# A change to a kernel

A Trainium2 kernel in raw Bass for eight cores. Each change is traced through the code before it is run; then its result is given, and at the end why.

## The inputs

From the reference program:

~~~python
D_MODEL = 1024
BATCH = 8
SEQ = 2048
DEPTH = 1
CHUNK = 128
A_GROUPS = 8
A_GROUP_DIM = D_MODEL // A_GROUPS
A_WIDTH = A_GROUPS * A_GROUP_DIM
B_HEADS = 16
B_HEAD_DIM = D_MODEL // B_HEADS
B_WIDTH = B_HEADS * B_HEAD_DIM
DILATED_PATTERNS = ((128, 1), (512, 4), (2048, 16))
N_BRANCHES = 2
D_FF = 4 * D_MODEL
EPS = 1e-6
IN_SPLITS = (A_WIDTH, 2 * A_WIDTH, 2 * A_WIDTH + B_WIDTH, 2 * A_WIDTH + 2 * B_WIDTH,
             2 * A_WIDTH + 3 * B_WIDTH, 2 * A_WIDTH + 3 * B_WIDTH + D_MODEL)
IN_COLS = 2 * A_WIDTH + 3 * B_WIDTH + N_BRANCHES * D_MODEL
kernel_name = "hybrid_gmlp_dilated_alibi_block"
def setup_inputs(seed: int = 0) -> dict:
    key = jax.random.key(seed)
    ks = jax.random.split(key, 20)
    f32 = jnp.float32
    def nrm(k, shape, scale):
        return jax.random.normal(k, shape, f32) * scale
    def gain(k, n):
        return 1.0 + nrm(k, (DEPTH, n), 0.02)
    return {
        "x": nrm(ks[0], (BATCH, SEQ, D_MODEL), 1.0),
        "norm_mix_pre": gain(ks[1], D_MODEL),
        "w_in": nrm(ks[2], (DEPTH, D_MODEL, IN_COLS), D_MODEL ** -0.5),
        "b_gate": nrm(ks[3], (DEPTH, N_BRANCHES, D_MODEL), 0.02),
        "ln_v_g": gain(ks[4], A_WIDTH),
        "ln_v_b": nrm(ks[5], (DEPTH, A_WIDTH), 0.02),
        "w_s": nrm(ks[6], (DEPTH, A_GROUPS, CHUNK, CHUNK), 0.5 * CHUNK ** -0.5),
        "b_s": 1.0 + nrm(ks[7], (DEPTH, A_GROUPS, CHUNK), 0.02),
        "w_a_proj": nrm(ks[8], (DEPTH, A_WIDTH, D_MODEL), A_WIDTH ** -0.5),
        "w_b_proj": nrm(ks[9], (DEPTH, B_WIDTH, D_MODEL), B_WIDTH ** -0.5),
        "w_out": nrm(ks[10], (DEPTH, D_MODEL, D_MODEL), D_MODEL ** -0.5),
        "norm_mix_post": gain(ks[11], D_MODEL),
        "norm_ffn_pre": gain(ks[12], D_MODEL),
        "w_ff1": nrm(ks[13], (DEPTH, D_MODEL, D_FF), D_MODEL ** -0.5),
        "w_ff2": nrm(ks[14], (DEPTH, D_FF, D_MODEL), D_FF ** -0.5),
        "norm_ffn_post": gain(ks[15], D_MODEL),
    }
~~~

## The kernel

This version passes the check below.

~~~python
import math
from contextlib import ExitStack
import numpy as np
import ml_dtypes
import concourse.bass as bass
import concourse.mybir as mybir
from concourse.bass_utils import run_bass_kernel_spmd
F32 = mybir.dt.float32
BF16 = mybir.dt.bfloat16
AF = mybir.ActivationFunctionType
ALU = mybir.AluOpType
EPS = 1e-6
SEQ = 2048
DM = 1024
NCORES = 8
ROWT = True
class Sched:
    ENGS = ("pe", "act", "dve", "pool", "sp")
    def __init__(self, nc):
        self.nc = nc
        self.es = ExitStack()
        self.lists = {e: [] for e in self.ENGS}
        self.sem = {e: self.es.enter_context(nc.semaphore("s_" + e)) for e in self.ENGS}
        self.cnt = {e: 0 for e in self.ENGS}
        self.waited = {e: {} for e in self.ENGS}
        self.lastw = {}
        self.readers = {}
        self.dma_sems = {}
        self.dma_cnt = {}
    def _need(self, eng, dep):
        key, sem, val = dep
        if key == eng and eng == "pe":
            return
        w = self.waited[eng]
        if w.get(key, 0) >= val:
            return
        w[key] = val
        self.lists[eng].append(("wait", sem, val))
    def _deps(self, eng, reads, writes):
        for b in list(reads) + list(writes):
            d = self.lastw.get(b)
            if d is not None:
                self._need(eng, d)
        for b in writes:
            for d in self.readers.get(b, ()):
                self._need(eng, d)
    def _mark(self, tok, reads, writes):
        for b in writes:
            self.lastw[b] = tok
            self.readers[b] = []
        for b in reads:
            self.readers.setdefault(b, []).append(tok)
    def op(self, eng, fn, reads=(), writes=(), signal=True):
        self._deps(eng, reads, writes)
        if signal:
            self.cnt[eng] += 1
            self.lists[eng].append(("op", fn, self.sem[eng], 1))
            tok = (eng, self.sem[eng], self.cnt[eng])
        else:
            self.lists[eng].append(("op", fn, None, 0))
            tok = (eng, self.sem[eng], self.cnt[eng] + 1)
        self._mark(tok, reads, writes)
    def dma(self, queue, fn, chan, reads=(), writes=()):
        if chan not in self.dma_sems:
            self.dma_sems[chan] = self.es.enter_context(self.nc.semaphore("d_" + str(chan)))
            self.dma_cnt[chan] = 0
        self._deps(queue, reads, writes)
        self.dma_cnt[chan] += 16
        sem = self.dma_sems[chan]
        self.lists[queue].append(("op", fn, sem, 16))
        tok = ("dma_" + str(chan), sem, self.dma_cnt[chan])
        self._mark(tok, reads, writes)
    def alias(self, new, olds):
        for nk in new:
            toks = self.readers.setdefault(nk, [])
            for o in olds:
                d = self.lastw.get(o)
                if d is not None:
                    toks.append(d)
                toks += self.readers.get(o, [])
    def barrier(self):
        toks = [(e, self.sem[e], self.cnt[e]) for e in ("pe", "act", "dve", "pool") if self.cnt[e] > 0]
        toks += [("dma_" + str(c), self.dma_sems[c], self.dma_cnt[c]) for c in self.dma_sems]
        for e in self.ENGS:
            for t in toks:
                if t[0] != e:
                    self._need(e, t)
                elif e != "pe":
                    self._need(e, t)
    def emit(self):
        nc = self.nc
        lists = self.lists
        def replay(lst, e):
            for it in lst:
                if it[0] == "wait":
                    e.wait_ge(it[1], it[2])
                else:
                    ins = it[1](e)
                    if it[2] is not None:
                        ins.then_inc(it[2], it[3])
        with nc.Block() as block:
            @block.tensor
            def _(e):
                replay(lists["pe"], e)
            @block.scalar
            def _(e):
                replay(lists["act"], e)
            @block.vector
            def _(e):
                replay(lists["dve"], e)
            @block.gpsimd
            def _(e):
                replay(lists["pool"], e)
            @block.sync
            def _(e):
                replay(lists["sp"], e)
        self.es.close()
class Arena:
    def __init__(self, nc, off):
        self.nc = nc
        self.off = off
    def get(self, name, shape, dt):
        size = (2 if dt == BF16 else 4) * math.prod(shape[1:])
        off = (self.off + 31) // 32 * 32
        self.off = off + size
        return self.nc.alloc_sbuf_tensor_at("sb_" + name, list(shape), dt, offset=off)
def blkk(T, rows, p, blk):
    if p == 0:
        return T[rows, 128 * blk:128 * blk + 128]
    if p == 1:
        s = 512 * (blk % 4) + blk // 4
        return T[rows, s:s + 509:4]
    return T[rows, blk:SEQ:16]
def natural(T, w):
    return T[:, 512 * w:512 * w + 512].rearrange("p (a i r) -> p a r i", a=4, i=8)
def blkq(T, rows, p, blk, n=1):
    if p == 0:
        return T[rows, 128 * blk:128 * blk + 128 * n]
    if p == 1:
        c, b = blk // 4, blk % 4
        return T[rows, :].rearrange("p (b m c i) -> p b m c i", b=16, m=4, c=4)[:, 4 * b:4 * b + 4 * n, :, c, :]
    return T[rows, :].rearrange("p (b r i) -> p b r i", b=16, r=16)[:, :, blk, :]
def build_nc():
    nc = bass.Bass("TRN2", target_bir_lowering=False)
    def din(name, shape, dt=F32):
        return nc.dram_tensor(name, list(shape), dt, kind="ExternalInput").ap()
    x_d = din("x", [SEQ, DM])
    win_d = din("w_in", [56, 128, 1024])
    wa_d = din("w_a", [8, 128, 1024])
    wb_d = din("w_b", [8, 128, 1024])
    wo_d = din("w_o", [128, 8, 1024])
    w1_d = din("w_1", [8, 128, 4096])
    w2_d = din("w_2", [8, 128, 4096])
    wsT_d = din("wsT", [128, 8, 128])
    bs_d = din("b_s", [1, 1024])
    lgrow_d = din("ln_g_row", [1, 1024])
    lb_d = din("ln_b", [128, 8])
    bg_d = din("b_gate", [128, 16])
    gains_d = din("gains", [4, 1024])
    ident_d = din("ident", [128, 128], BF16)
    identf_d = din("identf", [128, 128])
    mask_d = din("mask", [128, 128])
    ones_d = din("onesf", [128, 128])
    eb_d = din("eb", [128, 80, 128], BF16)
    out_d = nc.dram_tensor("out", [SEQ, DM], F32, kind="ExternalOutput").ap()
    den_d = nc.dram_tensor("den_scr", [16, SEQ], F32).ap()
    rden_d = nc.dram_tensor("rden_scr", [16, SEQ], F32).ap()
    w1s_d = nc.dram_tensor("w1_bf", [8, 128, 4096], BF16).ap()
    w2s_d = nc.dram_tensor("w2_bf", [8, 128, 4096], BF16).ap()
    S = Sched(nc)
    top = ExitStack()
    psum = lambda n, w: top.enter_context(nc.psum_tensor(n, [128, w], F32))
    psA = [psum(f"pst{k}", 512) for k in range(2)]
    psS = [psum(f"pss{k}", 1024) for k in range(2)]
    psC = [psum(f"psc{k}", 512) for k in range(2)]
    ps = [psA[0][:, :], psA[1][:, :], psS[0][:, 0:512], psS[0][:, 512:1024], psS[1][:, 0:512], psS[1][:, 512:1024],
          psC[0][:, :], psC[1][:, :]]
    PK = [f"ps{k}" for k in range(8)]
    tp = Arena(nc, nc.sbuf_base)
    at = lambda name, off, shape, dt: nc.alloc_sbuf_tensor_at("sb_" + name, list(shape), dt, offset=off)
    ident = tp.get("ident", [128, 128], BF16)
    identf = tp.get("identf", [128, 128], F32)
    stat = tp.get("stat", [128, 64], F32)
    hT = tp.get("hT", [128, 8, SEQ], BF16)
    ybT = tp.get("ybT", [128, 8, SEQ], BF16)
    base = (tp.off + 63) // 64 * 64
    ssq = stat[:, 0:16]
    rstd = stat[:, 16:32]
    varall = stat[:, 32:48]
    rstdv = stat[:, 48:64]
    def conv_dma(dst, src, key):
        return lambda: S.dma("pool", lambda e: e.dma_start(out=dst, in_=src), "cv_" + key[0], reads=[], writes=[key[0] + "s"])
    conv = [conv_dma(w1s_d[i], w1_d[i], ("w1", i)) for i in range(8)] + [conv_dma(w2s_d[i], w2_d[i], ("w2", i)) for i in range(8)]
    S.dma("sp", lambda e: e.dma_start(out=ident[:], in_=ident_d[:, :]), "c0a", writes=["ident"])
    def mm(out, lhsT, rhs, start, stop, reads, writes, signal):
        S.op("pe", lambda e: e.matmul(out, lhsT=lhsT, rhs=rhs, start=start, stop=stop, skip_group_check=True),
             reads=reads, writes=writes, signal=signal)
    def wblk(d, blk):
        return d[blk].rearrange("p (k c) -> p k c", k=8)
    HT = [f"hT{i}" for i in range(16)]
    ar1 = Arena(nc, base)
    wqkv, QT, KT, vaug = [None] * 2, [None] * 2, [None] * 2, [None] * 2
    for d in range(2):
        wqkv[d] = ar1.get(f"wqkv{d}", [128, 8, 384], BF16)
        QT[d] = [ar1.get(f"QT{d}_{h}", [128, SEQ], BF16) for h in range(1 if ROWT else 2)]
        KT[d] = ar1.get(f"KT{d}", [128, SEQ], BF16)
        vaug[d] = ar1.get(f"vaug{d}", [128, 48, 192], BF16)
    VT = ar1.get("VT", [128, SEQ], BF16)
    EBh = [ar1.get(f"EBh{i}", [128, 10, 128], BF16) for i in range(2)]
    NET, NPT, LAG = 3, 5, 2
    Et = [ar1.get(f"Et{i}", [128, 1024], BF16) for i in range(NET)]
    PT = [ar1.get(f"PT{i}", [128, 1024], BF16) for i in range(NPT)]
    denbc = ar1.get("denbc", [128, SEQ], F32)
    dsm = ar1.get("dsm", [32, 128], F32)
    ov = ar1.off
    accs = [ar1.get(f"acc{i}", [128, SEQ], F32) for i in range(2)]
    PT2 = [ar1.get(f"PTs{i}", [128, 1024], BF16) for i in range(4)]
    assert ar1.off <= nc.sbuf_usable_end, (ar1.off, nc.sbuf_usable_end)
    AT_KEYS = ["VT", "denbc", "dsm", "acc0", "acc1"] + [f"{n}{i}" for n, c in (
        ("wqkv", 2), ("KT", 2), ("vaug", 2), ("EBh", 2), ("Et", NET), ("PT", NPT), ("PTs", 4)) for i in range(c)] + \
        [f"QT{i}_{h}" for i in range(2) for h in range(2)]
    ar0 = Arena(nc, ov)
    gbc = ar0.get("gbc", [128, DM], F32)
    xt = [ar0.get(f"xt{i}", [128, DM], F32) for i in range(3)]
    xn = [ar0.get(f"xn{i}", [128, DM], BF16) for i in range(3)]
    junk = ar0.get("junk", [128, DM], BF16)
    assert ar0.off <= ar1.off
    def wload(hp):
        d = hp % 2
        for j in (2, 1, 0):
            S.dma("pool", lambda e, j=j: e.dma_start(out=wqkv[d][:, :, 128 * j:128 * j + 128], in_=wblk(win_d, 16 + 8 * j + hp)),
                  f"wqkv{d}{j}", writes=[f"wqkv{d}{j}"])
    wload(0)
    S.dma("sp", lambda e: e.dma_start(out=gbc[:], in_=gains_d[0:1, :].partition_broadcast(128)), "c1", writes=["gbc"])
    def p1A(i):
        b = i % 3
        S.dma("sp", lambda e: e.dma_start(out=xt[b][:], in_=x_d[128 * i:128 * i + 128, :]), f"x{b}", writes=[f"xt{b}"])
        S.op("act", lambda e: e.activation(out=junk[:], in_=xt[b][:], func=AF.Square, accum_out=ssq[:, i:i + 1]),
             reads=[f"xt{b}"], writes=["junk", f"ssq{i}"])
        S.op("act", lambda e: e.activation(out=rstd[:, i:i + 1], in_=ssq[:, i:i + 1], func=AF.Ln, scale=1.0 / DM, bias=EPS),
             reads=[f"ssq{i}"], writes=[f"rstd{i}"])
        S.op("act", lambda e: e.activation(out=rstd[:, i:i + 1], in_=rstd[:, i:i + 1], func=AF.Exp, scale=-0.5),
             reads=[], writes=[f"rstd{i}"])
        S.op("dve", lambda e: e.scalar_tensor_tensor(out=xn[b][:], in0=xt[b][:], scalar=rstd[:, i:i + 1],
                                                     in1=gbc[:], op0=ALU.mult, op1=ALU.mult),
             reads=[f"xt{b}", f"rstd{i}", "gbc"], writes=[f"xn{b}"])
    def p1B(i):
        b = i % 3
        pk = 2 + i % 4
        pbf = ps[pk].bitcast(BF16)
        for kc in range(8):
            S.op("pe", lambda e, kc=kc: e.transpose(out=pbf[:, kc * 128:(kc + 1) * 128],
                                                    in_=xn[b][:, kc * 128:(kc + 1) * 128], identity=ident[:]),
                 reads=[f"xn{b}", "ident"], writes=[PK[pk]], signal=(kc == 7))
        o = hT[:, :, 128 * i:128 * i + 128]
        if i % 2:
            S.op("act", lambda e: e.activation(out=o, in_=pbf.rearrange("p (k t) -> p k t", k=8), func=AF.Copy),
                 reads=[], writes=[PK[pk], f"hT{i}"])
        else:
            S.op("dve", lambda e: e.tensor_copy(out=o, in_=pbf.rearrange("p (k t) -> p k t", k=8)),
                 reads=[], writes=[PK[pk], f"hT{i}"])
    pctr = [0]
    def proj(hp, j, w):
        d = hp % 2
        pk = pctr[0] % 2
        pctr[0] += 1
        for kc in range(8):
            mm(ps[pk], wqkv[d][:, kc, 128 * j:128 * j + 128], hT[:, kc, 512 * w:512 * w + 512], kc == 0, kc == 7,
               [f"wqkv{d}{j}"] + HT[4 * w:4 * w + 4], [PK[pk]], kc == 7)
        sl = slice(512 * w, 512 * w + 512)
        if j == 0:
            if ROWT:
                S.op("act", lambda e: e.activation(out=QT[d][0][:, sl], in_=ps[pk], func=AF.Copy, scale=0.125),
                     reads=[], writes=[PK[pk], f"QT{d}_0"])
            else:
                for h in range(2):
                    S.op("act", lambda e, h=h: e.activation(out=QT[d][h][64 * h:64 * h + 64, sl], in_=ps[pk][64 * h:64 * h + 64, :],
                                                            func=AF.Copy, scale=0.125), reads=[], writes=[PK[pk], f"QT{d}_{h}"])
        elif j == 1:
            S.op("dve", lambda e: e.tensor_copy(out=natural(KT[d], w), in_=ps[pk].rearrange("p (a r i) -> p a r i", a=4, r=16)), reads=[], writes=[PK[pk], f"KT{d}"])
        else:
            S.op("act", lambda e: e.activation(out=natural(VT, w), in_=ps[pk].rearrange("p (a r i) -> p a r i", a=4, r=16), func=AF.Copy), reads=[], writes=[PK[pk], "VT"])
    def vtr(hp, p, half):
        d = hp % 2
        pk = pctr[0] % 2
        pctr[0] += 1
        pbf = ps[pk].bitcast(BF16)
        for bi in range(8):
            blk = 8 * half + bi
            S.op("pe", lambda e, blk=blk, bi=bi: e.transpose(
                out=pbf[:, 128 * bi:128 * bi + 128], in_=blkk(VT, slice(0, 128), p, blk), identity=ident[:]),
                reads=["VT", "ident"], writes=[PK[pk]], signal=(bi == 7))
        b0 = 16 * p + 8 * half
        o = vaug[d][:, b0:b0 + 8, :].rearrange("p b (s c) -> p b s c", s=3)[:, :, 0:3:2, :]
        S.op("dve", lambda e: e.tensor_copy(out=o, in_=pbf.rearrange("p (a h d) -> p a h d", a=8, h=2)),
             reads=[], writes=[PK[pk], f"vaug{d}"])
    def prep_items(hp):
        its = [lambda: wload(hp)]
        its += [lambda w=w: proj(hp, 2, w) for w in range(4)]
        its += [lambda w=w: proj(hp, 1, w) for w in range(4)]
        its += [lambda p=p, half=half: vtr(hp, p, half) for p in range(3) for half in range(2)]
        its += [lambda w=w: proj(hp, 0, w) for w in range(4)]
        return its
    for i in range(2):
        S.op("pool", lambda e, i=i: e.memset(vaug[i][:, :, 64:128], 1.0), reads=[], writes=[f"vaug{i}"])
        if not ROWT:
            S.op("pool", lambda e, i=i: e.memset(QT[i][0][64:128, :], 0.0), reads=[], writes=[f"QT{i}_0"])
            S.op("pool", lambda e, i=i: e.memset(QT[i][1][0:64, :], 0.0), reads=[], writes=[f"QT{i}_1"])
    todo = []
    for i in range(18):
        if i < 16:
            p1A(i)
        if i >= 2:
            p1B(i - 2)
            if (i - 2) % 4 == 3:
                w = (i - 2) // 4
                todo += [lambda j=j, w=w: proj(0, j, w) for j in (2, 1, 0)]
            elif todo:
                todo.pop(0)()
    while todo:
        todo.pop(0)()
    for p in range(3):
        for half in range(2):
            vtr(0, p, half)
    S.alias(["acc0", "acc1"] + [f"PTs{i}" for i in range(4)],
            ["gbc", "junk"] + [f"xt{i}" for i in range(3)] + [f"xn{i}" for i in range(3)])
    for i in range(2):
        S.dma("sp", lambda e, i=i: e.dma_start(out=EBh[i][:], in_=eb_d[:, 10 * i:10 * i + 10, :]), f"ebh{i}", writes=[f"EBh{i}"])
    deferred = []
    gs = [0]
    def run_deferred(force=False):
        while deferred and (force or deferred[0][0] <= gs[0]):
            deferred.pop(0)[1]()
    def make_jobs():
        jobs = [dict(p=2, n=-1, g=g, parts=[(4 * g + a, 1, 128 * a) for a in range(4)]) for g in range(4)]
        for n in range(4):
            last = (4 * n + 3, 1, 0)
            if n == 0:
                jobs.append(dict(p=0, n=0, parts=[(0, 2, 0), (3, 1, 256)]))
                jobs.append(dict(p=0, n=0, parts=[(1, 2, 0), (2, 2, 256)]))
                jobs.append(dict(p=1, n=0, parts=[(4 * c, 1, 128 * c) for c in range(4)]))
            else:
                jobs.append(dict(p=0, n=n, parts=[last, (4 * n - 1, -1, 128), (4 * n, 2, 256)]))
                jobs.append(dict(p=0, n=n, parts=[(4 * n + 1, 2, 0), (4 * n + 2, 2, 256)]))
                for cc in range(2):
                    jobs.append(dict(p=1, n=n, parts=[x for a in range(2) for x in (
                        (4 * (2 * cc + a) + n, 1, 256 * a), (4 * (2 * cc + a) + n - 1, -1, 256 * a + 128))]))
        return jobs
    jobs = make_jobs()
    nj = len(jobs)
    jc = [0]
    for hp in range(8):
        d = hp % 2
        nxt = prep_items(hp + 1) if hp < 7 else []
        pv = []
        def emit_s(k, hp=hp, d=d):
            J = jobs[k]
            p = J["p"]
            g = jc[0]
            jc[0] += 1
            slot = g % 2
            sk = [PK[2 + 2 * slot], PK[3 + 2 * slot]]
            for i, (kb, nq, col) in enumerate(J["parts"]):
                q0, nn = (kb + 1, 1) if nq == -1 else (kb, nq)
                for h in range(2):
                    if ROWT:
                        lhs = blkk(KT[d], slice(64 * h, 64 * h + 64), p, kb)
                        rhs = blkq(QT[d][0], slice(64 * h, 64 * h + 64), p, q0, nn)
                    else:
                        lhs = blkk(KT[d], slice(0, 128), p, kb)
                        rhs = blkq(QT[d][h], slice(0, 128), p, q0, nn)
                    mm(psS[slot][:, 512 * h + col:512 * h + col + 128 * nn], lhs, rhs, i == 0, True,
                       [f"KT{d}", f"QT{d}_0" if ROWT else f"QT{d}_{h}"], sk, i == len(J["parts"]) - 1 and h == 1)
            W = max(c + 128 * abs(nq) for _, nq, c in J["parts"])
            e = Et[g % NET]
            ek = f"Et{g % NET}"
            pt, ptk = (PT2[J["g"]], f"PTs{J['g']}") if p == 2 else (PT[g % NPT], f"PT{g % NPT}")
            v3 = lambda T: T[:].rearrange("p (h c) -> p h c", h=2)
            if W == 512:
                S.op("act", lambda en: en.activation(out=e[:], in_=psS[slot][:], func=AF.Exp), reads=[], writes=sk + [ek])
            else:
                S.op("act", lambda en: en.activation(out=v3(e)[:, :, 0:W], in_=v3(psS[slot])[:, :, 0:W], func=AF.Exp),
                     reads=[], writes=sk + [ek])
            EB = EBh[d][:].rearrange("p (h e) q -> p h e q", h=2)
            rk = [ek, f"EBh{d}"]
            cur1 = EB[:, :, 2 * p, :]
            if p == 2 or (p == 1 and J["n"] == 0):
                for h in range(2):
                    S.op("dve", lambda en, h=h: en.tensor_tensor(
                        out=v3(pt)[:, h, :].rearrange("p (a q) -> p a q", q=128), in0=v3(e)[:, h, :].rearrange("p (a q) -> p a q", q=128),
                        in1=EB[:, h, 2 * p:2 * p + 1, :].broadcast_to([128, 4, 128]), op=ALU.mult), reads=rk, writes=[ptk])
            elif W == 512:
                for h in range(2):
                    eb2 = EB[:, h, 2 * p:2 * p + 2, :].rearrange("p a q -> p (a q)")
                    S.op("dve", lambda en, h=h, eb2=eb2: en.tensor_tensor(
                        out=v3(pt)[:, h, :].rearrange("p (a q) -> p a q", q=256), in0=v3(e)[:, h, :].rearrange("p (a q) -> p a q", q=256),
                        in1=eb2.unsqueeze(1).broadcast_to([128, 2, 256]), op=ALU.mult), reads=rk, writes=[ptk])
            else:
                S.op("dve", lambda en: en.tensor_tensor(
                    out=v3(pt)[:, :, 0:256].rearrange("p h (a q) -> p h a q", a=2), in0=v3(e)[:, :, 0:256].rearrange("p h (a q) -> p h a q", a=2),
                    in1=EB[:, :, 2 * p:2 * p + 2, :], op=ALU.mult), reads=rk, writes=[ptk])
                S.op("dve", lambda en: en.tensor_tensor(out=v3(pt)[:, :, 256:384], in0=v3(e)[:, :, 256:384], in1=cur1, op=ALU.mult),
                     reads=rk, writes=[ptk])
            J["pt"], J["ptk"] = pt, ptk
        def emit_pv(k, d=d, hp=hp):
            J = jobs[k]
            n = J["n"]
            first = k == 0 or jobs[k - 1]["n"] != n
            last = k == nj - 1 or jobs[k + 1]["n"] != n
            for h in range(2):
                ac, ack = psC[h], PK[6 + h]
                lw = lambda blk, h=h: vaug[d][:, blk, 64 * h:64 * h + 128]
                if first:
                    for r in range(16):
                        T = PT2[r // 4]
                        mm(ac[:].rearrange("p (a r i) -> p a r i", a=4, r=16)[:, :, r, :], lw(32 + r),
                           T[:, 512 * h + 128 * (r % 4) + 32 * n:512 * h + 128 * (r % 4) + 32 * n + 32], r == 0, False,
                           [f"vaug{d}", f"PTs{r // 4}"], [ack], False)
                np_ = len(J["parts"])
                for i, (kb, nq, col) in enumerate(J["parts"]):
                    q0, nn = (kb + 1, 1) if nq == -1 else (kb, nq)
                    if J["p"] == 0:
                        o = ac[:, 128 * (q0 - 4 * n):128 * (q0 - 4 * n) + 128 * nn]
                    else:
                        o = ac[:].rearrange("p (a m c i) -> p a m c i", a=4, m=4, c=4)[:, :, :, kb // 4, :]
                    mm(o, lw(16 * J["p"] + kb), J["pt"][:, 512 * h + col:512 * h + col + 128 * nn], False, True,
                       [f"vaug{d}", J["ptk"]], [ack], i == np_ - 1)
                if last:
                    o = accs[h][:, 512 * n:512 * n + 512]
                    if h == 0:
                        S.op("act", lambda e, o=o, ac=ac: e.activation(out=o, in_=ac[:], func=AF.Copy),
                             reads=[], writes=[ack, "acc0"])
                    else:
                        S.op("dve", lambda e, o=o, ac=ac: e.tensor_copy(out=o, in_=ac[:]), reads=[], writes=[ack, "acc1"])
            if k == nj - 1:
                def norm():
                    S.dma("sp", lambda e: e.dma_start(out=den_d[2 * hp:2 * hp + 1, :], in_=accs[0][64:65, :]), "den0", reads=["acc0"], writes=["dend"])
                    S.dma("sp", lambda e: e.dma_start(out=den_d[2 * hp + 1:2 * hp + 2, :], in_=accs[1][0:1, :]), "den1", reads=["acc1"], writes=["dend1"])
                    S.dma("sp", lambda e: e.dma_start(out=dsm[:], in_=den_d[2 * hp:2 * hp + 2].rearrange("h (a b) -> (h a) b", a=16)), "den2",
                          reads=["dend", "dend1"], writes=["dsm"])
                def norm2():
                    S.op("dve", lambda e: e.reciprocal(out=dsm[:], in_=dsm[:]), reads=[], writes=["dsm"])
                    S.dma("sp", lambda e: e.dma_start(out=rden_d[2 * hp:2 * hp + 2].rearrange("h (a b) -> (h a) b", a=16), in_=dsm[:]), "den3",
                          reads=["dsm"], writes=["rdend"])
                    for h in range(2):
                        S.dma("sp", lambda e, h=h: e.dma_start(out=denbc[64 * h:64 * h + 64, :],
                                                               in_=rden_d[2 * hp + h:2 * hp + h + 1, :].partition_broadcast(64)),
                              f"den4{h}", reads=["rdend"], writes=["denbc"])
                def fin(h, half):
                    def f():
                        r, c = slice(64 * h, 64 * h + 64), slice(1024 * half, 1024 * half + 1024)
                        S.op("dve", lambda e: e.tensor_tensor(out=ybT[r, hp, c], in0=accs[h][r, c], in1=denbc[r, c], op=ALU.mult),
                             reads=[f"acc{h}", "denbc"], writes=[f"yb{hp}"])
                    return f
                deferred.append((gs[0], norm))
                deferred.append((gs[0] + 3, norm2))
                for h in range(2):
                    for half in range(2):
                        deferred.append((gs[0] + 5 + h, fin(h, half)))
        ptr = 0
        for k in range(nj):
            emit_s(k)
            gs[0] += 1
            if nxt:
                nxt.pop(0)()
            run_deferred()
            while ptr < nj and ptr <= k - LAG and (ptr >= 4 or True):
                if jobs[ptr]["n"] >= 0:
                    emit_pv(ptr)
                ptr += 1
            if k % 8 == 5 and conv:
                conv.pop(0)()
        while ptr < nj:
            emit_pv(ptr)
            ptr += 1
        while nxt:
            nxt.pop(0)()
        if hp < 6:
            S.dma("sp", lambda e, d=d, hp=hp: e.dma_start(out=EBh[d][:], in_=eb_d[:, 10 * (hp + 2):10 * (hp + 2) + 10, :]), f"ebh{d}", writes=[f"EBh{d}"])
    while conv:
        conv.pop(0)()
    wv = at("wv", base, [128, 8, 1024], BF16)
    wua = at("wua", base + 16384, [128, 8, 1024], BF16)
    S.alias(["wv", "wua"], AT_KEYS + [f"wqkv{i}{j}" for i in range(2) for j in range(3)])
    for j8 in range(8):
        S.dma("pool", lambda e, j8=j8: e.dma_start(out=wv[:, :, 128 * j8:128 * j8 + 128], in_=wblk(win_d, 8 + j8)),
              "wv", writes=["wv"])
    for j8 in range(8):
        S.dma("pool", lambda e, j8=j8: e.dma_start(out=wua[:, :, 128 * j8:128 * j8 + 128], in_=wblk(win_d, j8)),
              "wua", writes=["wua"])
    run_deferred(force=True)
    S.barrier()
    yaT = at("yaT", base + 32768, [128, 8, SEQ], BF16)
    gc = at("gc", base + 65536, [128, 16, 1024], BF16)
    CBASE = base + 65536
    ar2 = Arena(nc, base + 98304)
    gv = [ar2.get(f"gv{i}", [128, DM], F32) for i in range(2)]
    bst = ar2.get("bst", [128, 16], F32)
    wsTf = ar2.get("wsTf", [128, 8, 128], F32)
    maskt = ar2.get("maskt", [128, 128], F32)
    onesf = ar2.get("onesf", [128, 128], F32)
    BS = ar2.get("BS", [128, 8, 128], F32)
    R = ar2.get("R", [128, 8, 128], F32)
    lb = ar2.get("lb", [128, 8], F32)
    wsn = [ar2.get(f"wsn{i}", [128, 8, 128], BF16) for i in range(2)]
    tmpm = [ar2.get(f"tmpm{i}", [128, 4, 128], BF16) for i in range(2)]
    lgbc = ar2.get("lgbc", [128, DM], F32)
    assert ar2.off <= nc.sbuf_usable_end
    S.dma("sp", lambda e: e.dma_start(out=lgbc[:], in_=lgrow_d[0:1, :].partition_broadcast(128)), "c1b", writes=["lgbc"])
    S.dma("sp", lambda e: e.dma_start(out=wsTf[:], in_=wsT_d[:, :, :]), "c2a", writes=["wsTf"])
    S.dma("sp", lambda e: e.dma_start(out=maskt[:], in_=mask_d[:, :]), "c2b", writes=["maskt"])
    S.dma("sp", lambda e: e.dma_start(out=onesf[:], in_=ones_d[:, :]), "c2c", writes=["onesf"])
    S.dma("sp", lambda e: e.dma_start(out=BS[:].rearrange("p g t -> p (g t)"), in_=bs_d[0:1, :].partition_broadcast(128)),
          "c2d", writes=["BS"])
    S.dma("sp", lambda e: e.dma_start(out=lb[:], in_=lb_d[:, :]), "c2f", writes=["lb"])
    S.dma("sp", lambda e: e.dma_start(out=identf[:], in_=identf_d[:, :]), "c0b", writes=["identf"])
    if True:
        for n in range(16):
            pk = 2 * (n % 2)
            gvn, gk = gv[n % 2], f"gv{n % 2}"
            for hf in range(2):
                for kc in range(8):
                    mm(ps[pk + hf], hT[:, kc, 128 * n:128 * n + 128], wv[:, kc, 512 * hf:512 * hf + 512],
                       kc == 0, kc == 7, [f"hT{n}", "wv"], [PK[pk + hf]], kc == 7)
                S.op("act", lambda e, hf=hf, pk=pk, gvn=gvn: e.activation(out=gvn[:, 512 * hf:512 * hf + 512], in_=ps[pk + hf],
                                                                 func=AF.Gelu_apprx_tanh),
                     reads=[], writes=[PK[pk + hf], f"{gk}{hf}"])
                S.op("dve", lambda e, hf=hf, gvn=gvn: e.bn_stats(out=bst[:, 6 * hf:6 * hf + 6], in_=gvn[:, 512 * hf:512 * hf + 512]),
                     reads=[f"{gk}{hf}"], writes=["bst"])
            S.op("dve", lambda e: e.bn_aggr(out=bst[:, 12:14], in_=bst[:, 0:12]), reads=["bst"], writes=["bst"])
            S.op("dve", lambda e, n=n, gvn=gvn: e.scalar_tensor_tensor(out=gc[:, n, :], in0=gvn[:], scalar=bst[:, 12:13], in1=lgbc[:],
                                                              op0=ALU.subtract, op1=ALU.mult),
                 reads=[f"{gk}0", f"{gk}1", "bst", "lgbc"], writes=[f"gc{n}"])
            S.op("dve", lambda e, n=n: e.tensor_copy(out=varall[:, n:n + 1], in_=bst[:, 13:14]),
                 reads=["bst"], writes=["stat"])
        S.op("dve", lambda e: e.tensor_tensor(out=wsTf[:], in0=wsTf[:], in1=maskt[:].unsqueeze(1).broadcast_to([128, 8, 128]),
                                              op=ALU.mult), reads=["wsTf", "maskt"], writes=["wsTf"])
        for hf in range(2):
            mm(ps[4 + hf], onesf[:], wsTf[:, 4 * hf:4 * hf + 4, :].rearrange("p g t -> p (g t)"), True, True,
               ["onesf", "wsTf"], [PK[4 + hf]], True)
            for gi in range(4):
                g = 4 * hf + gi
                S.op("dve", lambda e, g=g, gi=gi, hf=hf: e.scalar_tensor_tensor(
                    out=R[:, g, :], in0=ps[4 + hf][:, 128 * gi:128 * gi + 128], scalar=lb[:, g:g + 1], in1=BS[:, g, :],
                    op0=ALU.mult, op1=ALU.add), reads=["lb", "BS"], writes=[PK[4 + hf], "R"])
        def emit_rstdv():
            S.op("act", lambda e: e.activation(out=rstdv, in_=varall, func=AF.Ln, scale=1.0, bias=EPS),
                 reads=["stat"], writes=["stat"])
            S.op("act", lambda e: e.activation(out=rstdv, in_=rstdv, func=AF.Exp, scale=-0.5),
                 reads=["stat"], writes=["stat"])
        def mkwsn(n):
            b = n % 2
            S.op("dve", lambda e: e.tensor_scalar(out=wsn[b][:], in0=wsTf[:], scalar1=rstdv[:, n:n + 1], scalar2=1.0,
                                                  op0=ALU.mult, op1=ALU.mult),
                 reads=["wsTf", "stat"], writes=[f"wsn{b}"])
        def gate_mm(n):
            b = n % 2
            for hf in range(2):
                pk = (2 * n + hf) % 4
                for gi in range(4):
                    g = 4 * hf + gi
                    mm(ps[pk][:, 128 * gi:128 * gi + 128], gc[:, n, 128 * g:128 * g + 128], wsn[b][:, g, :], gi == 0, True,
                       [f"gc{n}", f"wsn{b}"], [PK[pk]], gi == 3)
        def gate_ev(n):
            for hf in range(2):
                pk = (2 * n + hf) % 4
                tb = (2 * n + hf) % 2
                S.op("dve", lambda e, hf=hf, pk=pk, tb=tb: e.tensor_tensor(
                    out=tmpm[tb][:].rearrange("p a t -> p (a t)"), in0=ps[pk][:, :],
                    in1=R[:, 4 * hf:4 * hf + 4, :].rearrange("p a t -> p (a t)"), op=ALU.add),
                    reads=["R"], writes=[PK[pk], f"tmpm{tb}"])
                yv = yaT[:, 4 * hf:4 * hf + 4, 128 * n:128 * n + 128]
                S.op("pool", lambda e, yv=yv, tb=tb: e.tensor_tensor(out=yv, in0=yv, in1=tmpm[tb][:], op=ALU.mult),
                     reads=[f"tmpm{tb}"], writes=[f"ya{c}_{n // 4}" for c in range(4 * hf, 4 * hf + 4)])
        gsteps = []
        def add_gate_window(w):
            for n in range(4 * w, 4 * w + 4):
                gsteps.append(lambda n=n: (mkwsn(n), gate_mm(n)))
                gsteps.append(lambda n=n: gate_ev(n))
        for w in range(4):
            for cb in range(8):
                pk = 4 + (w * 8 + cb) % 4
                for kc in range(8):
                    mm(ps[pk][:, :], wua[:, kc, 128 * cb:128 * cb + 128], hT[:, kc, 512 * w:512 * w + 512], kc == 0, kc == 7,
                       ["wua"] + HT[4 * w:4 * w + 4], [PK[pk]], kc == 7)
                S.op("act", lambda e, cb=cb, w=w, pk=pk: e.activation(out=yaT[:, cb, 512 * w:512 * w + 512], in_=ps[pk][:, :],
                                                                      func=AF.Gelu_apprx_tanh),
                     reads=[], writes=[PK[pk], f"ya{cb}_{w}"])
                if gsteps:
                    gsteps.pop(0)()
            if w == 0:
                emit_rstdv()
            add_gate_window(w)
        while gsteps:
            gsteps.pop(0)()
        S.barrier()
    YA = [f"ya{c}_{w}" for c in range(8) for w in range(4)]
    YB = [f"yb{hp}" for hp in range(8)]
    ar = Arena(nc, CBASE)
    merged = at("merged", base + 0, [128, 8, SEQ], BF16)
    wout = ar.get("wout", [128, 8, 1024], BF16)
    gb3 = ar.get("gb3", [128, 3, DM], F32)
    for k in range(3):
        S.dma("sp", lambda e, k=k: e.dma_start(out=gb3[:, k, :], in_=gains_d[k + 1:k + 2, :].partition_broadcast(128)),
              "c5", writes=["gb3"])
    if True:
        arc = Arena(nc, ar.off)
        wg = [arc.get(f"wg{i}", [128, 8, 512], BF16) for i in range(2)]
        bg = arc.get("bg", [128, 16], F32)
        sg = [arc.get(f"sg{i}", [128, 512], F32) for i in range(2)]
        tA = arc.get("tA", [128, 512], F32)
        S.dma("sp", lambda e: e.dma_start(out=bg[:], in_=bg_d[:, :]), "c4", writes=["bg"])
        S.op("dve", lambda e: e.tensor_scalar(out=bg[:], in0=bg[:], scalar1=-1.0, scalar2=0.0, op0=ALU.mult, op1=ALU.add),
             reads=["bg"], writes=["bg"])
        for cb in range(8):
            b = cb % 2
            srcs = [wblk(win_d, 40 + cb), wblk(win_d, 48 + cb), wblk(wa_d, cb), wblk(wb_d, cb)]
            for j in range(4):
                S.dma("pool", lambda e, j=j, b=b, src=srcs[j]: e.dma_start(out=wg[b][:, :, 128 * j:128 * j + 128], in_=src),
                      f"wg{b}", writes=[f"wg{b}"])
            if cb == 1:
                for hf in range(2):
                    S.dma("pool", lambda e, hf=hf: e.dma_start(out=wout[:, :, 512 * hf:512 * hf + 512],
                                                               in_=wo_d[:, :, 512 * hf:512 * hf + 512]), "wout", writes=["wout"])
            for w in range(4):
                acts = [hT, hT, yaT, ybT]
                rd = [HT[4 * w:4 * w + 4], HT[4 * w:4 * w + 4], YA, YB]
                po = 4 * ((cb * 4 + w) % 2)
                for j in range(4):
                    pk = po + j
                    for kc in range(8):
                        mm(ps[pk][:, :], wg[b][:, kc, 128 * j:128 * j + 128], acts[j][:, kc, 512 * w:512 * w + 512],
                           kc == 0, kc == 7, [f"wg{b}"] + rd[j], [PK[pk]], kc == 7)
                for j in range(2):
                    S.op("act", lambda e, j=j, cb=cb, po=po: e.activation(out=sg[j][:], in_=ps[po + j][:, :], func=AF.Exp, scale=-1.0,
                                                                   bias=bg[:, 8 * j + cb:8 * j + cb + 1]),
                         reads=["bg"], writes=[PK[po + j], f"sg{j}"])
                    S.op("act", lambda e, j=j: e.activation(out=sg[j][:], in_=sg[j][:], func=AF.Ln, scale=1.0, bias=1.0),
                         reads=[f"sg{j}"], writes=[f"sg{j}"])
                    S.op("act", lambda e, j=j: e.activation(out=sg[j][:], in_=sg[j][:], func=AF.Exp, scale=-1.0),
                         reads=[f"sg{j}"], writes=[f"sg{j}"])
                S.op("dve", lambda e, po=po: e.tensor_tensor(out=tA[:], in0=ps[po + 2][:, :], in1=sg[0][:], op=ALU.mult),
                     reads=["sg0"], writes=[PK[po + 2], "tA"])
                S.op("dve", lambda e, po=po: e.tensor_tensor(out=sg[1][:], in0=ps[po + 3][:, :], in1=sg[1][:], op=ALU.mult),
                     reads=["sg1"], writes=[PK[po + 3], "sg1"])
                S.op("dve", lambda e, cb=cb, w=w: e.tensor_tensor(out=merged[:, cb, 512 * w:512 * w + 512], in0=tA[:], in1=sg[1][:],
                                                                  op=ALU.add),
                     reads=["tA", "sg1"], writes=[f"mg{w}"])
        S.barrier()
    hid = hT[:].rearrange("p k t -> p (k t)").rearrange("p (f t) -> p f t", f=32)
    yaf = yaT[:].rearrange("p k t -> p (k t)").bitcast(F32)
    fT = yaf[:, 4096:8192].rearrange("p (c t) -> p c t", c=8)
    b1f = ybT[:].rearrange("p k t -> p (k t)")
    w1b = [b1f[:, 8192 + 4096 * i:8192 + 4096 * (i + 1)].rearrange("p (k c) -> p k c", k=8) for i in range(2)]
    if True:
        ard = Arena(nc, ar.off)
        xo = [ard.get(f"xo{i}", [128, DM], F32) for i in range(2)]
        x1b = b1f[:, 0:8192].bitcast(F32).rearrange("p (t d) -> p t d", t=4)
        x1s = [yaf[:, 0:4096].rearrange("p (t d) -> p t d", t=4), x1b]
        t1 = ard.get("t1", [128, DM], F32)
        xn3 = [ard.get(f"xn3{i}", [128, DM], BF16) for i in range(4)]
        junk3 = ard.get("junk3", [128, 512], BF16)
        h2T = ard.get("h2T", [128, 8, 512], BF16)
        w2b = [ard.get(f"w2b{i}", [128, 32, 128], BF16) for i in range(2)]
        st3 = ard.get("st3", [128, 16], F32)
        xoctr = [0]
        def post_norm(pk0, gidx, addin, addkey, outap, outkey, scol):
            sk = f"st3_{scol}"
            for hf in range(2):
                S.op("act", lambda e, hf=hf: e.activation(out=junk3[:], in_=ps[pk0 + hf][:, :], func=AF.Square,
                                                          accum_out=st3[:, scol + hf:scol + hf + 1]),
                     reads=[], writes=[PK[pk0 + hf], "junk3", sk])
            S.op("dve", lambda e: e.tensor_tensor(out=st3[:, scol:scol + 1], in0=st3[:, scol:scol + 1], in1=st3[:, scol + 1:scol + 2],
                                                  op=ALU.add), reads=[], writes=[sk])
            S.op("act", lambda e: e.activation(out=st3[:, scol:scol + 1], in_=st3[:, scol:scol + 1], func=AF.Ln, scale=1.0 / DM, bias=EPS),
                 reads=[], writes=[sk])
            S.op("act", lambda e: e.activation(out=st3[:, scol:scol + 1], in_=st3[:, scol:scol + 1], func=AF.Exp, scale=-0.5),
                 reads=[], writes=[sk])
            for hf in range(2):
                S.op("dve", lambda e, hf=hf: e.scalar_tensor_tensor(
                    out=t1[:, 512 * hf:512 * hf + 512], in0=ps[pk0 + hf][:, :], scalar=st3[:, scol:scol + 1],
                    in1=gb3[:, gidx, 512 * hf:512 * hf + 512], op0=ALU.mult, op1=ALU.mult),
                    reads=[sk, "gb3"], writes=[PK[pk0 + hf], "t1"])
            S.op("dve", lambda e: e.tensor_tensor(out=outap, in0=t1[:], in1=addin, op=ALU.add),
                 reads=["t1", addkey], writes=[outkey])
        def front_mm(w, ti):
            i = 4 * w + ti
            x1 = x1s[w % 2]
            b = xoctr[0] % 2
            xoctr[0] += 1
            S.dma("sp", lambda e: e.dma_start(out=xo[b][:], in_=x_d[128 * i:128 * i + 128, :]), f"xo{b}", writes=[f"xo{b}"])
            pk0 = 2 * (ti % 2)
            for hf in range(2):
                for kc in range(8):
                    mm(ps[pk0 + hf][:, :], merged[:, kc, 128 * i:128 * i + 128], wout[:, kc, 512 * hf:512 * hf + 512],
                       kc == 0, kc == 7, [f"mg{w}", "wout"], [PK[pk0 + hf]], kc == 7)
            x1k = f"x1_{w % 2}_{ti}"
            post_norm(pk0, 0, xo[b][:], f"xo{b}", x1[:, ti, :], x1k, 4 * (ti % 2))
            sc = 8 + ti
            S.op("act", lambda e: e.activation(out=xn3[ti][:], in_=x1[:, ti, :], func=AF.Square, accum_out=st3[:, sc:sc + 1]),
                 reads=[x1k], writes=[f"xn3{ti}", f"st3_{sc}"])
            S.op("act", lambda e: e.activation(out=st3[:, sc:sc + 1], in_=st3[:, sc:sc + 1], func=AF.Ln, scale=1.0 / DM, bias=EPS),
                 reads=[], writes=[f"st3_{sc}"])
            S.op("act", lambda e: e.activation(out=st3[:, sc:sc + 1], in_=st3[:, sc:sc + 1], func=AF.Exp, scale=-0.5),
                 reads=[], writes=[f"st3_{sc}"])
            S.op("dve", lambda e: e.scalar_tensor_tensor(out=xn3[ti][:], in0=x1[:, ti, :], scalar=st3[:, sc:sc + 1], in1=gb3[:, 1, :],
                                                         op0=ALU.mult, op1=ALU.mult),
                 reads=[x1k, f"st3_{sc}", "gb3"], writes=[f"xn3{ti}"])
        def front_tr(w, ti):
            pk = 6 + ti % 2
            pbf = ps[pk][:].bitcast(BF16)
            for kc in range(8):
                S.op("pe", lambda e, kc=kc: e.transpose(out=pbf[:, kc * 128:(kc + 1) * 128],
                                                        in_=xn3[ti][:, kc * 128:(kc + 1) * 128], identity=ident[:]),
                     reads=[f"xn3{ti}", "ident"], writes=[PK[pk]], signal=(kc == 7))
            S.op("act", lambda e: e.activation(out=h2T[:, :, 128 * ti:128 * ti + 128],
                                               in_=pbf.rearrange("p (k t) -> p k t", k=8), func=AF.Copy),
                 reads=[], writes=[PK[pk], "h2T"])
        def tail_tile(w, ti):
            x1 = x1s[w % 2]
            i = 4 * w + ti
            pk0 = 2 * (ti % 2)
            for cb in range(8):
                S.op("pe", lambda e, cb=cb: e.transpose(
                    out=ps[pk0 + cb // 4][:, 128 * (cb % 4):128 * (cb % 4) + 128], in_=fT[:, cb, 128 * ti:128 * ti + 128],
                    identity=identf[:]), reads=FT + ["identf"], writes=[PK[pk0 + cb // 4]], signal=(cb % 4 == 3))
            ob = xoctr[0] % 2
            xoctr[0] += 1
            post_norm(pk0, 2, x1[:, ti, :], f"x1_{w % 2}_{ti}", xo[ob][:], f"xo{ob}", 4 * (ti % 2) + 2)
            S.dma("sp", lambda e: e.dma_start(out=out_d[128 * i:128 * i + 128, :], in_=xo[ob][:]), f"xo{ob}",
                  reads=[f"xo{ob}"], writes=[f"outd{ob}"])
        front_mm(0, 0)
        front_mm(0, 1)
        front_tr(0, 0)
        front_mm(0, 2)
        front_tr(0, 1)
        front_mm(0, 3)
        front_tr(0, 2)
        front_tr(0, 3)
        HID = [f"hid{fb}" for fb in range(32)]
        FT = [f"fT{cb}" for cb in range(8)]
        for w in range(4):
            for fq in range(8):
                b = fq % 2
                S.dma("pool", lambda e, fq=fq, b=b: e.dma_start(out=w1b[b], in_=w1s_d[fq].rearrange("p (k c) -> p k c", k=8)),
                      f"w1b{b}", writes=[f"w1b{b}"])
                for f4 in range(4):
                    fb = 4 * fq + f4
                    pk = 4 + fb % 4
                    for kc in range(8):
                        mm(ps[pk][:, :], w1b[b][:, kc, 128 * f4:128 * f4 + 128], h2T[:, kc, :], kc == 0, kc == 7,
                           [f"w1b{b}", "h2T"], [PK[pk]], kc == 7)
                    S.op("act", lambda e, fb=fb, pk=pk: e.activation(out=hid[:, fb, :], in_=ps[pk][:, :], func=AF.Relu),
                         reads=[], writes=[PK[pk], f"hid{fb}"])
                    S.op("dve", lambda e, fb=fb: e.tensor_tensor(out=hid[:, fb, :], in0=hid[:, fb, :], in1=hid[:, fb, :], op=ALU.mult),
                         reads=[], writes=[f"hid{fb}"])
                if w > 0 and fq % 2 == 0:
                    tail_tile(w - 1, fq // 2)
                if w < 3 and fq % 2 == 1:
                    front_mm(w + 1, fq // 2)
            for cb in range(8):
                b = cb % 2
                S.dma("pool", lambda e, cb=cb, b=b: e.dma_start(
                    out=w2b[b][:], in_=w2s_d[cb].rearrange("p (f c) -> p f c", f=32)), f"w2b{b}", writes=[f"w2b{b}"])
                pk = 4 + cb % 2
                for fb in range(32):
                    mm(ps[pk][:, :], w2b[b][:, fb, :], hid[:, fb, :], fb == 0, fb == 31, [f"w2b{b}"] + (HID if fb == 0 else []),
                       [PK[pk]], fb == 31)
                S.op("act", lambda e, cb=cb, pk=pk: e.activation(out=fT[:, cb, :], in_=ps[pk][:, :], func=AF.Copy),
                     reads=[], writes=[PK[pk], f"fT{cb}"])
                if w < 3 and cb % 2 == 0:
                    front_tr(w + 1, cb // 2)
            if w == 3:
                for ti in range(4):
                    tail_tile(3, ti)
        S.barrier()
        top.close()
    S.emit()
    return nc
_CACHE = {}
def _consts():
    if "c" in _CACHE:
        return _CACHE["c"]
    bf = ml_dtypes.bfloat16
    ident = np.eye(128, dtype=np.float32)
    k = np.arange(128)[:, None].astype(np.float64)
    q = np.arange(128)[None, :].astype(np.float64)
    pos = np.arange(128)
    p0 = 16 * (pos % 8) + pos // 8
    p1 = 32 * (pos // 32) + 4 * (pos % 8) + pos // 8 % 4
    prm = [p0, p1, pos]
    mask = (k <= q).astype(np.float32)[np.ix_(p0, p0)]
    eb = np.zeros((128, 80, 128), np.float32)
    dils = (1.0, 4.0, 16.0)
    for h in range(16):
        slope = 2.0 ** (-8.0 * (h + 1) / 16.0)
        for p in range(3):
            cur = np.where(k <= q, np.exp(-slope * dils[p] * (q - k)), 0.0)
            prev = np.where(k >= q, np.exp(-slope * dils[p] * (q + 128.0 - k)), 0.0)
            cur, prev = cur[:, prm[p]], prev[:, prm[p]]
            if p < 2:
                eb[:, h * 5 + 2 * p, :] = cur
                eb[:, h * 5 + 2 * p + 1, :] = prev
            else:
                eb[:, h * 5 + 4, :] = cur
    c = {"ident": ident.astype(bf), "identf": ident, "mask": mask, "onesf": np.ones((128, 128), np.float32),
         "eb": eb.astype(bf)}
    _CACHE["c"] = c
    return c
def kernel(x, norm_mix_pre, w_in, b_gate, ln_v_g, ln_v_b, w_s, b_s, w_a_proj, w_b_proj, w_out,
           norm_mix_post, norm_ffn_pre, w_ff1, w_ff2, norm_ffn_post):
    f = lambda a: np.ascontiguousarray(np.asarray(a, dtype=np.float32))
    x = f(x)
    x = np.ascontiguousarray(x.reshape(NCORES, 16, 8, 16, DM).transpose(0, 1, 3, 2, 4)).reshape(NCORES, SEQ, DM)
    pos = np.arange(128)
    p0 = 16 * (pos % 8) + pos // 8
    def kmaj(w, k):
        w = f(w)
        return np.ascontiguousarray(w.reshape(k, 128, w.shape[-1]).transpose(1, 0, 2))
    shared = dict(_consts())
    def kblk(w):
        w = f(w)
        nb = w.shape[1] // 128
        return np.ascontiguousarray(w.reshape(8, 128, nb, 128).transpose(2, 1, 0, 3)).reshape(nb, 128, 1024)
    shared["w_in"] = kblk(np.asarray(w_in)[0])
    shared["w_a"] = kblk(np.asarray(w_a_proj)[0])
    shared["w_b"] = kblk(np.asarray(w_b_proj)[0])
    shared["w_o"] = kmaj(np.asarray(w_out)[0], 8)
    shared["w_1"] = np.ascontiguousarray(kmaj(np.asarray(w_ff1)[0], 8).reshape(128, 8, 8, 512).transpose(2, 0, 1, 3)).reshape(8, 128, 4096)
    w2 = f(np.asarray(w_ff2)[0]).reshape(2, 16, 128, 8, 128).transpose(3, 0, 2, 1, 4)
    shared["w_2"] = np.ascontiguousarray(w2.reshape(8, 2, 128, 2048).transpose(0, 2, 1, 3)).reshape(8, 128, 4096)
    shared["wsT"] = np.ascontiguousarray(f(w_s)[0].transpose(2, 0, 1)[p0][:, :, p0])
    shared["b_s"] = np.ascontiguousarray(f(b_s)[0][:, p0]).reshape(1, 1024)
    shared["ln_g_row"] = f(ln_v_g)[0].reshape(1, 1024)
    shared["ln_b"] = np.ascontiguousarray(f(ln_v_b)[0].reshape(8, 128).T)
    shared["b_gate"] = np.ascontiguousarray(f(b_gate)[0].reshape(2, 8, 128).transpose(2, 0, 1).reshape(128, 16))
    shared["gains"] = np.ascontiguousarray(np.stack([f(norm_mix_pre)[0], f(norm_mix_post)[0], f(norm_ffn_pre)[0],
                                                     f(norm_ffn_post)[0]], axis=0))
    if "nc" not in _CACHE:
        _CACHE["nc"] = build_nc()
    nc = _CACHE["nc"]
    in_maps = []
    for c in range(NCORES):
        m = dict(shared)
        m["x"] = x[c]
        in_maps.append(m)
    res = run_bass_kernel_spmd(nc, in_maps, core_ids=list(range(NCORES)))
    out = np.stack([np.asarray(r["out"], dtype=np.float32) for r in res.results], axis=0)
    out = out.reshape(NCORES, 16, 16, 8, DM).transpose(0, 1, 3, 2, 4)
    return np.ascontiguousarray(out).reshape(NCORES, SEQ, DM)
~~~

## The check

Each version is built for the chip and then run in the instruction-level simulator with its race detector on. The run must end, and the outputs must be finite and agree with the reference within bounds. A version can fail by a data race, a semaphore race, a deadlock, NaN or inf, wrong values, a read of memory that it has not written, or a refusal by the build. The simulator fills memory that was never written with NaN and refuses most reads of bytes that still belong to an earlier tile. The race detector takes semaphore waits and drains, with what follows from them, as order. Queue order serves between TensorE's matmuls and transposes, except in the row-tile case below; on another engine it does not order a compute instruction's write after an earlier compute instruction's read, whatever the distance. It also counts as data races, when nothing orders them, two engines on one PSUM bank and 32-partition quadrant, reads included; two matmuls from different row tiles of one tiling mode into one bank and quadrant; and two Pool instructions in which different Q7 cores both read or both write the same 16 partitions, the cores being counted from each operand's start partition. A wait on an engine's compute instruction covers its earlier compute instructions. Most reads of SBUF or PSUM bytes last written under another tensor's name are refused, padding included.

## Change 1, to the kernel above

~~~diff
--- before.py
+++ after.py
@@ -13,7 +13,7 @@
 SEQ = 2048
 DM = 1024
 NCORES = 8
-ROWT = True
+ROWT = False
 class Sched:
     ENGS = ("pe", "act", "dve", "pool", "sp")
     def __init__(self, nc):
~~~

### Trace

1. The diff has one hunk: `ROWT = False`. It switches five places. `QT[d]` gets two tiles per `d` in `ar1`. `proj` with `j == 0` emits two half-partition activations under keys `QT{d}_{h}`. Four new Pool memsets appear. `emit_s` uses 128-row `lhs` and `rhs`. Its read key becomes `QT{d}_{h}`.

2. Space: does `assert ar1.off <= nc.sbuf_usable_end` hold? Bytes per partition follow.
`tp`: ident 256 + identf 512 + stat 256 + hT 32768 + ybT 32768 = 66560.
Per `d` before the change: wqkv 6144 + QT 4096 + KT 4096 + vaug 18432 = 32768, so 65536 for two.
VT 4096, EBh 5120, Et 6144, PT 10240, denbc 8192, dsm 512, accs 16384, PT2 8192 sum to 58880.
Old `ar1` is 124416. New `ar1` is 124416 + 8192 = 132608, ending 199168 past `sbuf_base`.
`sbuf_usable_end` is not printed. The Trainium skill, "SBUF — State Buffer", gives about 208 KiB (212992) usable.
The FFN phase already reaches further. CBASE offset 65536 + wout 16384 + gb3 12288 = 94208. Adding xo 8192, t1 4096, xn3 8192, junk3 1024, h2T 8192, w2b 16384 and st3 64 (46144) gives 140352 past `base`. That exceeds 132608, so the new layout fits.

3. `ar0` starts at `ov`, which moves by 8192 together with `accs` and `PT2`. Its size is 4096 + 12288 + 6144 + 2048 = 24576, equal to 16384 + 8192. `assert ar0.off <= ar1.off` still holds with equality, and the alias list covers the same tiles.

4. `wv` and `wua` cover `base` to `base + 32768`. The new order there is wqkv0 (0–6144), QT0_0 (–10240), QT0_1 (–14336), KT0 (–18432), vaug0 (–36864). `AT_KEYS` holds `QT{i}_{h}` for both `i` and both `h`, plus KT and vaug, and the alias adds `wqkv{i}{j}`. The deferred `accs`, `denbc`, `dsm` and `ybT` work lies outside that range. `yaT` and `gc` are used only after `S.barrier()`.

5. Memsets: `QT[i][0][64:128, :]` and `QT[i][1][0:64, :]` are bf16 SBUF, legal for GpSimd, with start partitions 64 and 0. Who writes all bytes before the first read? `proj` writes rows 0:64 of `QT[d][0]` and rows 64:128 of `QT[d][1]`, for w = 0..3, i.e. columns 0..2047. The memsets write the complementary rows over all columns. No byte read by `rhs` is unwritten, and nothing overwrites the zeros until `wv`.

6. Pool neighbours. The queue is three `wload(0)` DMAs, then vaug0 (pool count 1), QT0_0 (2), QT0_1 (3), vaug1 (4), QT1_0 (5), QT1_1 (6). The keys are distinct and fresh, so no waits stand between them. Do different Q7 cores write the same 16 partitions? Counted from the start partition, the QT0_0 memset puts cores 0–3 on partitions 64–127, where the vaug0 memset has cores 4–7, and likewise for count 4 against 5, and count 2 against 4. The bytes are in different tensors. The Trainium skill, "GPSIMD Engine Reference", gives a fixed ownership of partitions per core and warns only of reading another core's writes. The check's rule, however, counts cores from each operand's start partition and names two writes to the same 16 partitions, with no condition on shared bytes. Under that rule counts 1 and 2 conflict.

7. Is anything ordering counts 1 and 2? `_deps` looks only at `lastw` and `readers` of `QT0_0`, both empty, so no `wait_ge` on `s_pool` precedes the second memset. The same skill page states that a core starts the next Pool instruction as soon as its own share is finished. In the passing version every Pool compute operand starts at partition 0 over 128 partitions, so the core mapping was identical; this memset is the first operand starting at 64. The suspicion stands.

8. ACT writes. For hp 0, w 0, h 0, `lastw["QT0_0"]` is pool 2, so ACT waits for it, and for pool 3 at h 1. Both list `PK[pk]` in writes, so they wait for the last matmul. Input and output partitions match. For hp 2, the writes wait on PE readers; an unsignalled token resolves to `cnt + 1`, the job's final matmul.

9. Matmuls: K = 128, and the zero rows cancel the other head's keys. KT is fully written and finite. h 0 writes bank columns 0–511 and h 1 writes 512–1023, with `start` at `i == 0` per bank as before. All use one row tile, so no row-tile conflict arises, and the values are unchanged.

10. Space, initialisation, PSUM flags and values close. The open item is the unordered pair `memset(vaug[0][:, :, 64:128])` and `memset(QT[0][0][64:128, :])`, issued at the very start. By the stated rule it is expected to be reported as a data race. A pass would follow only if the detector also requires overlapping bytes.

Verdict before the run: it fails with a data race (chance of passing: 35 in 100).

### Result

The version failed with a data race.

~~~text
RaceCondition: Serialization hazard (Pool instruction with Q7 core 4 writing SBUF partitions 64-79 then Pool instruction with Q7 core 0 writing SBUF partitions 64-79): the earlier instruction is Pool instruction #8 and engine Pool is only synchronized with Pool instructions through #4 when the current instruction issues; two Q7 cores both reading, or both writing, the same 16 SBUF partitions at the same time can corrupt data and hang the Pool engine (seen on trn2 hardware). Make the Pool engine wait for the earlier instruction's completion before it issues the current one.
Earlier instruction:
I-14242 :  PL Memset out=[dt.bfloat16@sb_vaug0_52_set+64:[[9216, 128], [192, 48], [1, 64]]] mode=Const constant=16256  update:S[s_pool]++1
Current instruction:
I-14243 :  PL Memset out=[dt.bfloat16@sb_QT0_0_49_set+131072:[[2048, 64], [1, 2048]]] mode=Const constant=0  update:S[s_pool]++1
~~~

## Trying a fix

Steps 6 and 7 found this. Pool instruction #8 is the `sb_vaug0` memset, count 1; the current one is `sb_QT0_0`, count 2, on partitions 64-79. Starting the `QT[i][0]` memset at partition 0 cures all its pairs, counts 2 against 4 and 4 against 5 included.

~~~diff
--- before.py
+++ after.py
@@ -305,5 +305,5 @@
         S.op("pool", lambda e, i=i: e.memset(vaug[i][:, :, 64:128], 1.0), reads=[], writes=[f"vaug{i}"])
         if not ROWT:
-            S.op("pool", lambda e, i=i: e.memset(QT[i][0][64:128, :], 0.0), reads=[], writes=[f"QT{i}_0"])
+            S.op("pool", lambda e, i=i: e.memset(QT[i][0][:, :], 0.0), reads=[], writes=[f"QT{i}_0"])
             S.op("pool", lambda e, i=i: e.memset(QT[i][1][0:64, :], 0.0), reads=[], writes=[f"QT{i}_1"])
     todo = []
~~~

All six Pool memsets now start at partition 0, so each 16 partitions always belong to one core. The new risk is that the memset also covers rows 0:64, which `proj` fills; the key `QT{i}_0` makes ACT wait for the memset first, so the data survives. Rows 64:128 stay zero, and neither space nor semaphore counts change. A fault hidden behind this early race, in the half-partition writes or the 128-row matmuls, remains possible but unlikely. Chance of passing: 90 in 100.

The patched version passed the check.

The run confirms that the patched version has no reported race and agrees with the reference within bounds; it was not run on a chip. The patch cures the fault, since every Pool memset now gives each core the same partitions. It adds no wait and gives up no part of the change. The only cost is zeroing rows 0:64 of `QT[i][0]` as well, which `proj` overwrites before any matmul reads them.

## Why change 1 failed

The check's rule decides the case, and the message repeats it: different Q7 cores may not both write the same 16 partitions unordered, whatever the bytes, with cores counted from each operand's start partition. Before the change no wait stood between the two `vaug` memsets either. The Pool compute operands all started at partition 0 over 128 partitions, so each core kept its partitions.

The message says that the overlap can corrupt data and hang Pool, as seen on trn2 hardware.

The trace in hindsight. Steps 6 and 7 decided it: they named the pair that was reported and the missing wait. The fixed ownership of partitions per core stated in step 6 is false for a Pool compute instruction, whose cores are counted from the operand's start partition. Step 2 rested on the unprinted `sbuf_usable_end`, bounded by the larger FFN layout (140352 against 132608), and the build confirms the fit. The result settles the doubt of step 10: the detector needs no overlapping bytes. The further pairs of step 6 were not reported before the run stopped, and in the patched version they too have matching cores. Its pass agrees with steps 2, 3, 4, 8 and 9 in the simulator. The conclusion of step 5 holds as well, though the `QT[i][0]` memset now covers all rows and relies on the wait of step 8 to come before the ACT writes.

To carry over. When a change adds a Pool compute instruction whose operand starts at a partition other than that of Pool instructions not ordered with it, map cores from each start partition. Where different cores would both read or both write the same 16 partitions, even in different tensors, either order the two instructions by a wait or, as the patch does, choose start partitions that give those partitions to the same core.
